# A change to a kernel

A Trainium2 kernel in Tile. Each change is traced through the code before it is run; then its result is given, and at the end why.

## The inputs

From the reference program:

~~~python
D_MODEL = 1024
BATCH = 1
SEQ = 2048
DEPTH = 1
D_MIX = D_MODEL
HEAD_DIM = 64
N_Q_HEADS = 8
N_KV_HEADS = 2
Q_PER_KV = N_Q_HEADS // N_KV_HEADS
D_ATTN = N_Q_HEADS * HEAD_DIM
D_CONV = D_MIX - D_ATTN
CONV_WIDTH = 31
WINDOW = 128
BLOCK = 128
N_BUCKETS = 32
MAX_EXACT = N_BUCKETS // 2
MAX_DISTANCE = 128
D_FF = int(math.ceil(8 * D_MODEL / 3 / 256) * 256)
EPS = 1e-6
D_Q = N_Q_HEADS * HEAD_DIM
D_KV = N_KV_HEADS * HEAD_DIM
D_IN = D_Q + 2 * D_KV + 2 * D_CONV
kernel_name = "hymba_conformer_swa_sink_hybrid"
_drawn_inputs = setup_inputs
def setup_inputs(seed: int = 0) -> dict:
    key = jax.random.key(seed)
    ks = jax.random.split(key, 20)
    f = jnp.float32
    nrm = lambda k, shp, sc: jax.random.normal(k, shp, f) * sc
    gain = lambda k, n: 1.0 + 0.05 * jax.random.normal(k, (n,), f)
    return {
        "x": jax.random.normal(ks[0], (BATCH, SEQ, D_MODEL), f),
        "mix_pre_g": gain(ks[1], D_MODEL),
        "mix_post_g": gain(ks[2], D_MODEL),
        "ffn_pre_g": gain(ks[3], D_MODEL),
        "ffn_post_g": gain(ks[4], D_MODEL),
        "w_in": nrm(ks[5], (D_MODEL, D_IN), D_MODEL ** -0.5),
        "conv_dw": nrm(ks[6], (CONV_WIDTH, D_CONV), CONV_WIDTH ** -0.5),
        "conv_dw_b": nrm(ks[7], (D_CONV,), 0.02),
        "conv_ln_g": gain(ks[8], D_CONV),
        "conv_ln_b": nrm(ks[9], (D_CONV,), 0.02),
        "w_conv_pw": nrm(ks[10], (D_CONV, D_CONV), D_CONV ** -0.5),
        "attn_sinks": nrm(ks[11], (N_Q_HEADS,), 0.5),
        "rel_bias": nrm(ks[12], (N_BUCKETS, N_Q_HEADS), 0.5),
        "w_out": nrm(ks[13], (D_MIX, D_MODEL), D_MIX ** -0.5),
        "w_gate": nrm(ks[14], (D_MODEL, D_FF), D_MODEL ** -0.5),
        "w_up": nrm(ks[15], (D_MODEL, D_FF), D_MODEL ** -0.5),
        "w_down": nrm(ks[16], (D_FF, D_MODEL), D_FF ** -0.5),
    }
def setup_inputs(seed=0):
    import zlib
    import numpy as np
    out = dict(_drawn_inputs(seed))
    spreads = {}
    factors = {'conv_ln_b': 3.676, 'attn_sinks': 8.0}
    for name, (base, spread) in spreads.items():
        noise = np.random.default_rng([zlib.crc32(name.encode()), seed]).standard_normal(out[name].shape)
        drawn = base * np.exp(spread * noise) if base else spread * noise
        out[name] = __import__('jax').numpy.asarray(drawn.astype(out[name].dtype))
    for name, factor in factors.items():
        out[name] = (out[name] * factor).astype(out[name].dtype)
    return out
~~~

## The kernel

This version passes the check below. Parts that the changes do not touch are left out, as marked.

~~~python
import math
from contextlib import ExitStack
import numpy as np
import concourse.bacc as bacc
import concourse.bass as bass
import concourse.tile as tile
from concourse import bass_utils, mybir
from concourse._compat import with_exitstack
from concourse.masks import make_identity
F32 = mybir.dt.float32
F32R = mybir.dt.float32r
BF16 = mybir.dt.bfloat16
I8 = mybir.dt.int8
I32 = mybir.dt.int32
AF = mybir.ActivationFunctionType
ALU = mybir.AluOpType
PSUM = bass.MemoryType.PSUM
DRAM = bass.MemoryType.DRAM
S = 2048
D = 1024
DFF = 2816
P = 128
T = 512
NT = S // T
KC = D // P
NF = DFF // P
TAPS = 31
HALO = TAPS - 1
EPS = 1e-6
NEG = -1e30
@with_exitstack
def layer_kernel(ctx, tc, x, xT, cols, rows, sinks, relb, onehot, w_in, w_four, w_pw, w_out, w_gate, w_up, w_down, out):
    nc = tc.nc
    ctx.enter_context(nc.allow_non_contiguous_dma(reason="broadcast and skewed constant loads"))
    cst = ctx.enter_context(tc.tile_pool(name="cst", bufs=1))
    sb = ctx.enter_context(tc.tile_pool(name="sb", bufs=1))
    ps = ctx.enter_context(tc.tile_pool(name="ps", bufs=1, space=PSUM))
    dr = ctx.enter_context(tc.tile_pool(name="dr", bufs=1, space=DRAM))
    uid = [0]
    lab = ["X0"]
    def nm(s):
        uid[0] += 1
        return f"{s}@{lab[0]}_{uid[0]}"
    BUFS = dict(x=4, p=4, wx=1, gb=2, hl=8, ql=4, chl=5, mid=4, mb=2, fa=4, at=2, fc=3, glu=2, g2=1, y2=1, yt=1, raw=2, w=6, vd=2)
    def t_(tag, shape, dt=F32):
        return sb.tile(list(shape), dt, tag=tag, name=nm(tag), bufs=BUFS[tag])
    def f4(tag, shape=(P, D)):
        return t_(tag, shape)
    def f2(tag, shape=(P, T)):
        return t_(tag, shape)
    def hl(tag):
        return t_(tag, (P, 2, T), F32R)
    def sm(n, dt=F32):
        kind = "A" if lab[0][0] == "G" else lab[0][0]
        return sb.tile([P, 8], dt, tag="sm" + kind, name=nm("sm"), bufs={"C": 8, "W": 4}.get(kind, 16))[:, 0:n]
    def bank(tag, bufs):
        return ps.tile([P, T], F32, tag=tag, name=nm(tag), bufs=bufs)
    mm = lambda: bank("mm", 4)
    tr = lambda: bank("tr", 3)
    ct = lambda: bank("ct", 1)
# ... lines 61 to 63 left out
    def dve(op):
        def emit(*args, **kw):
# ... lines 66 to 68 left out
            elif pace["main"] is not None and pace["main"] is not pace["tied"]:
                tc.add_manual_dep(
# ... lines 71 to 84 left out
    def mat(*args, **kw):
        r = nc.tensor.matmul(*args, **kw)
        if not inlane[0]:
            lead_pe[0] = r
        return r
    def tied(r):
        if lead_pe[0] is not None and lead_pe[0] is not r:
            after_first(lead_pe[0], r)
        return r
    later = []
    def defer(n, emit):
        later.append([n, emit])
    def run_later():
        for item in later:
            item[0] -= 1
        while later and later[0][0] <= 0:
            later.pop(0)[1]()
    def split_w(raw, tag, low=None, made=False, on_pool=True):
        w = tag if not isinstance(tag, str) else hl(tag)
        if made:
            nc.sync.dma_start(w[:, 1].bitcast(F32), low)
        act(w[:, 0], raw, AF.Copy)
        if not made:
            (ptt if on_pool else vtt)(w[:, 1], raw, w[:, 0].bitcast(F32), ALU.subtract)
            if low is not None:
                (nc.gpsimd if on_pool or lab[0][0] == "W" else nc.sync).dma_start(low, w[:, 1].bitcast(F32))
        return w
    def weight(src, low, made, raw=None, on_pool=True):
        if raw is None:
            raw = t_("raw", (P, 2, T))
            nc.sync.dma_start(raw, src)
        return [split_w(raw[:, n], "w", low[n], made, on_pool) for n in range(2)]
    def kweight(u, made, raw=None):
        hs = weight(w_in[u].rearrange("p (a b) -> p a b", a=2), lo_in[u], made, raw, False)
        return [(hs[k // 4][:, 0, (k % 4) * P : (k % 4 + 1) * P], hs[k // 4][:, 1, (k % 4) * P : (k % 4 + 1) * P]) for k in range(KC)]
    def rsqrt(ssq, n, mean_over, beside_taps=True):
        v = sm(n)
        y = sm(n)
        t = sm(n)
        vts(v, ssq, 1.0 / mean_over, EPS, ALU.mult, ALU.add)
        vts(y.bitcast(I32), v.bitcast(I32), 1, None, ALU.logical_shift_right)
        vts(y.bitcast(I32), y.bitcast(I32), -1, 0x5F3759DF, ALU.mult, ALU.add)
        for _ in range(3):
            if beside_taps:
                ptt(t, y, y, ALU.mult)
                ptt(t, t, v, ALU.mult)
                nc.gpsimd.tensor_scalar(t, t, -0.5, 1.5, ALU.mult, ALU.add)
                ptt(y, t, y, ALU.mult)
            else:
                vtt(t, y, y, ALU.mult)
                stt(t, v, -0.5, t, ALU.mult, ALU.mult)
                stt(y, t, 1.5, y, ALU.add, ALU.mult)
        return y
    def rsqrt_one(a, b, behind):
        v, y, w, vs = (sm(1) for _ in range(4))
        first = stt(v, a, EPS, b, ALU.add, ALU.add)
        if behind is not None:
            after_first(behind, first)
        vts(y.bitcast(I32), v.bitcast(I32), 1, None, ALU.logical_shift_right)
        vts(y.bitcast(I32), y.bitcast(I32), -1, 0x5F3759DF, ALU.mult, ALU.add)
        vts(vs, v, -(2.0**-13), None, ALU.mult)
        for f, d in ((v, -3.0), (v, -12.0), (vs, 3 * 2.0**-5)):
            stt(w, y, f, y, ALU.mult, ALU.mult)
            stt(y, w, d, y, ALU.add, ALU.mult)
        return y
    def after_first(first, r, how=mybir.DependencyClass.NoSync):
        tc.add_manual_dep(
            r.ins,
            first.ins.name,
            mybir.DependencyInfo(how, mybir.DependencyReason.DATA),
            reason="order",
        )
    def three(o, pairs, first=True, last=True):
        n = 3 * len(pairs)
        i = 0
        for (sh, sl), (mh, ml) in pairs:
            for a, b in ((sh, mh), (sh, ml), (sl, mh)):
                mat(o, a, b, start=first and i == 0, stop=last and i == n - 1)
                i += 1
    lo_in = dr.tile([2 * KC - 2, 2, P, T], F32, name="lo_in")
    lo_out = dr.tile([2, KC, P, T], F32, name="lo_out")
    ident = cst.tile([P, P], F32, name="ident")
    make_identity(nc, ident)
    NCOL = cols.shape[1]
    colt = cst.tile([P, NCOL], F32, name="colt")
    nc.sync.dma_start(colt, cols)
    junk = cst.tile([P, D], BF16, name="junk")
# ... lines 172 to 182 left out
    ones = cst.tile([P, 1], F32, name="ones")
# ... lines 184 to 192 left out
    lnh = cst.tile([P, 8], F32, name="lnh")
    vts(lnh, colt[:, 20:28], 0.5, None, ALU.mult)
    snk = cst.tile([P, 8], F32, name="snk")
    nc.sync.dma_start(snk, sinks.partition_broadcast(P))
    nsnk = cst.tile([P, 8], F32, name="nsnk")
    vts(nsnk, snk, -1.0, None, ALU.mult)
    mixT = dr.tile([KC, P, S], F32, name="mixT")
    h_scr = dr.tile([S, D], F32, name="h_scr")
    w_join = dr.tile([4, P, D], F32, name="w_join")
    neg = cst.tile([P, 1], F32, name="neg")
    nc.vector.memset(neg, NEG)
    upper = cst.tile([P, P], I8, name="upper")
# ... lines 205 to 208 left out
    kz = cst.tile([P, 2, P + T], F32R, name="kz")
    nc.gpsimd.memset(kz[:, :, 0:P].bitcast(F32), 0.0)
    vtok = cst.tile([P, 5, P], F32, name="vtok")
    glu_scr = dr.tile([4, P, S], F32, name="glu_scr")
    hn_scr = dr.tile([S, D], F32, name="hn_scr")
    y_scr = dr.tile([4, P, S], F32, name="y_scr")
# ... lines 215 to 217 left out
    def load_x(t):
        lab[0] = f"A{t}"
        xs = []
        for i in range(4):
            xt = f4("x", (P, 2, T))
            nc.sync.dma_start(xt, xT[2 * i : 2 * i + 2, :, t * T : (t + 1) * T].rearrange("c p t -> p c t"))
            xs.append(xt)
        started.add(f"x{t}")
        return [xs]
    rn = {}
    def row_norms(ts, tag):
        lab[0] = f"A{ts[0]}"
        n = 4 * len(ts)
        ssq = sm(n)
        for i in range(n):
            xt = f4(tag)
            r0 = ts[0] * T + i * P
            nc.sync.dma_start(xt, x[r0 : r0 + P])
            act(junk, xt, AF.Square, accum_out=ssq[:, i : i + 1])
        r = rsqrt(ssq, n, D)
        for j, t in enumerate(ts):
            rn[t] = r[:, 4 * j : 4 * j + 4]
    def sum_squares(t, xs):
        lab[0] = f"A{t}"
        acc = f2("gb")
        for i in range(4):
            sq = f4("wx", (P, 2, T))
            act(sq, xs[i], AF.Square)
            for j in range(2):
                if i == 0 and j == 0:
                    continue
                vtt(acc, sq[:, 0] if i == 0 else acc, sq[:, j], ALU.add)
        return acc
    def norm_x(t, xs, acc):
        lab[0] = f"A{t}"
        bank_of = mm if t else ct
# ... lines 254 to 287 left out
    def stage_a(t, hn, done_with, hooks, post=None):
        L = f"A{t}"
        lab[0] = L
        rb = None
        def proj(u, bank_of=mm):
            raw = None
            if post and u in (6, 7):
                if u == 6:
                    early_raw.append(t_("yt", (P, 2, 2, T)))
                raw = early_raw[0][:, u - 6]
                nc.sync.dma_start(raw, w_in[u].rearrange("p (a b) -> p a b", a=2))
            w = kweight(u, t > 0, raw)
            o = bank_of()
            for k in range(KC):
                three(o, [(w[k], (hn[k][:, 0], hn[k][:, 1]))], k == 0, k == KC - 1)
            return o
# ... lines 304 to 325 left out
        def step(u):
            if u in hooks:
                hooks[u]()
            lab[0] = L
# ... lines 330 to 411 left out
    def stage_b(t):
        L = f"B{t}"
        q = qs[t]
        def freed(r):
            done_.append(r)
# ... lines 417 to 474 left out
        def back(b):
# ... lines 476 to 482 left out
            for g in range(2):
# ... lines 484 to 488 left out
                for i in range(4):
                    nc.tensor.transpose(o[:, i * P : (i + 1) * P], pr[:, 4 * g + i], ident)
                freed(act(pg[:, 1], o, AF.Copy))
                if not first:
# ... lines 493 to 500 left out
                    )
                pt.append(pg)
                yield 0.9
            yield YP
            lab[0] = L
            o = tr()
            lead = None
            for kb in (1,) if first else (0, 1):
                for g in (1, 0):
                    sl = slice(64 * g, 64 * g + 64)
                    r = mat(o[sl], vtok[:, b + 1, sl] if kb else vd[:, sl], pt[g][:, kb], start=first or kb == 0, stop=kb == 1)
                    if lead is None:
                        lead = r
                        pq = tc.cur_priority
# ... lines 515 to 525 left out
        live = {}
        def scores():
            for b in range(4):
                yield from front(b)
                if 0 < b < 3:
                    yield from back(b - 1)
        def rest():
            yield from back(2)
            yield YC
            yield from back(3)
        return scores(), rest()
    def conv_in(t, c):
        n = T if t < 2 else 2 * T
        g = (t_("glu", (P, 544)) if t < 2 else t_("g2", (P, HALO + 2 * T)))[:, 0 : HALO + n]
        if t == 0:
            nc.vector.memset(g[:, 0:HALO], 0.0)
            nc.sync.dma_start(g[:, HALO:], glu_scr[c, :, 0:T])
        else:
            nc.sync.dma_start(g, glu_scr[c, :, t * T - HALO : t * T + n])
        y = f2("fc") if t < 2 and c % 2 else t_("y2", (P, 2 * T))[:, 0:n]
        vts(y, g[:, 0:n], dwh[:, c, 0:1], dwb[:, c : c + 1], ALU.mult, ALU.add)
        return g, y
    def turner(yts, ycs, bank_of):
        def turn(c):
            b = bank_of()
            for s in range(4):
                nc.tensor.transpose(b[:, s * P : (s + 1) * P], ycs[c][:, s * P : (s + 1) * P], ident)
            n = 4 // len(yts)
            for i, yt in enumerate(yts):
                act(yt[:, :, c * P : (c + 1) * P], b[:, i * n * P : (i + 1) * n * P].rearrange("p (s c) -> p s c", c=P), AF.Copy)
        return turn
    def stage_taps(t):
        L = f"C{t}"
        n = T if t < 2 else 2 * T
        for c in range(4):
            while f"g{t if t < 2 else 3}{c}" not in started:
                yield None
            lab[0] = L
            g, y = conv_in(t, c)
            for j in range(1, TAPS):
                stt(y, g[:, j : j + n], dwh[:, c, j : j + 1], y, ALU.mult, ALU.add)
                yield 0.68 if t < 2 else 1.28
                lab[0] = L
            nc.sync.dma_start(y_scr[c, :, t * T : t * T + n], y)
            yield 0.68
    def stage_tail(t, bank_of=ct, sink=None, held=lambda c: False):
        L = f"C{t}"
        lab[0] = L
        if sink:
            yts = [t_("mid", (P, 2, 4 * P)) for _ in range(2)]
        else:
            yts = [t_("yt", (P, 4, 4 * P))]
        ycs = []
        turn = turner(yts, ycs, bank_of)
        ahead, step_, rest_, back_ = PACE[t > 1]
        def load(c):
            lab[0] = L
            if c < 4:
                ycs.append(f2("at" if sink else "fc"))
                nc.sync.dma_start(ycs[c], y_scr[c, :, t * T : (t + 1) * T])
        if ahead:
            load(0)
            yield ahead
        for c in range(4):
            load(c + 1 if ahead else c)
            turn(c)
            yield step_
        lab[0] = L
        rows_ = [yt[:, s] for yt in yts for s in range(yt.shape[1])]
        mv = sm(8).rearrange("p (s a) -> p s a", a=2)
        for s in range(4):
            st = sm(6)
            nc.vector.bn_stats(st, rows_[s])
            nc.vector.bn_aggr(mv[:, s], st)
        r = rsqrt(mv[:, :, 1], 4, 1.0, False)
        nmr = sm(4)
        stt(nmr, mv[:, :, 0], -1.0, r, ALU.mult, ALU.mult)
        yield rest_
        lab[0] = L
        for s in range(4):
            act(rows_[s], rows_[s], AF.Identity, scale=r[:, s : s + 1], bias=nmr[:, s : s + 1])
        for c in range(4):
            b = bank_of()
            for s in range(4):
                nc.tensor.transpose(b[:, s * P : (s + 1) * P], rows_[s][:, c * P : (c + 1) * P], ident)
            th = f2("fc")
            act(th, b, AF.Tanh, scale=lnh[:, c : c + 1], bias=lnh[:, 4 + c : 5 + c])
            v = f2("fc")
            act(v, b, AF.Identity, scale=ln_g[:, c : c + 1], bias=ln_b[:, c : c + 1])
            stt(v, th, 1.0, v, ALU.add, ALU.mult)
            nc.sync.dma_start(mixT[4 + c, :, t * T : (t + 1) * T], v)
            started.add(f"v{t}{c}")
            while held(c):
                yield None
            if sink:
                sink(c, v)
            yield back_
            lab[0] = L
    spare = []
    def spare_tile():
        if not spare:
            spare.append(t_("mb", (P, 2, T)))
        return spare[0]
    def stage_join():
# ... lines 630 to 633 left out
        def load(i):
            if i < len(srcs):
                lab[0] = "J0"
                raws[i] = spare_tile() if i % 2 else f4("wx", (P, 2, T))
                nc.sync.dma_start(raws[i], srcs[i])
        load(0)
# ... lines 640 to 642 left out
        for k in range(4):
            for n in range(2):
                lab[0] = "J0"
                right.append(split_w(raws[k][:, n], "mid" if k < 2 else "chl", on_pool=False))
            yield JS
            load(k + 2)
            yield JS
        for mp in range(2):
# ... lines 651 to 654 left out
            for m in range(2):
                for n in range(2):
                    lab[0] = "J0"
                    o = ct()
                    three(o, [((left[m][:, 0, k], left[m][:, 1, k]), (right[2 * k + n][:, 0], right[2 * k + n][:, 1])) for k in range(4)])
                    z = f2("fa")
# ... lines 661 to 665 left out
    def stage_x():
        lab[0] = "X0"
        rel = cst.tile([32, 8], F32, name="rel")
# ... lines 669 to 675 left out
        b_scr = dr.tile([8, 2 * P], F32, name="b_scr")
# ... lines 677 to 695 left out
    def ss(s):
        return slice((s % 4) * P, (s % 4 + 1) * P)
    def block_half(acc, units, n, first, L, bank_of, s0=0):
        cs = slice(n * T, (n + 1) * T)
        for i in range(len(acc)):
            s = i + s0
            lab[0] = L
            o = bank_of()
            three(o, [((a[s // 4][:, 0, ss(s)], a[s // 4][:, 1, ss(s)]), (w[:, 0], w[:, 1])) for a, w in units])
            if first:
                act(acc[i][:, cs], o, AF.Copy)
            else:
                vtt(acc[i][:, cs], acc[i][:, cs], o, ALU.add)
            yield 0.65 * len(units)
    def load_gb(row):
        gb = []
        for n in range(2):
            t = f2("gb")
            nc.sync.dma_start(t, rows[row, n * T : (n + 1) * T].partition_broadcast(P))
            gb.append(t)
        return gb
    def post_scale(acc, gb, r):
        for n in range(2):
            cs = slice(n * T, (n + 1) * T)
            tied(stt(acc[:, cs], acc[:, cs], r, gb[n], ALU.mult, ALU.mult))
    def stage_w(w, spill, G, atag, htag, mtag, bank_of, norm=None):
        L = f"W{w}"
        lab[0] = L
        acc = [f4(atag) for _ in range(4)]
        def operand(m):
            a = hl(htag)
            act(a[:, 0], m, AF.Copy)
            vtt(a[:, 1], m, a[:, 0].bitcast(F32), ALU.subtract)
            return [a]
        def acts(gi, ms=None):
            return [operand(m) for m in ms or load(gi)]
        stage = spare_tile() if w == 1 else None
        def load(gi):
            ms = []
            pair_ = stage if w else t_("wx", (P, 2, T)) if gi == 0 else None
            for c in range(G * gi, G * gi + G):
                ms.append(pair_[:, c % 2] if pair_ is not None else f2(mtag))
                nc.sync.dma_start(ms[-1], mixT[c, :, w * T : (w + 1) * T])
            return ms
# ... lines 740 to 744 left out
        for gi in range(KC // G):
            aa = nxt
            for n in range(2):
                lab[0] = L
                more = gi + 1 < KC // G
                if n == 0 and more:
                    if G * gi + G == 4:
                        ld.until(f"C{w}")
                        lab[0] = L
                    rows_next = load(gi + 1)
# ... lines 755 to 757 left out
                ws = weight(src[:, :, n * T : (n + 1) * T].rearrange("c p t -> p c t"),
                            lo_out[n, 2 * gi : 2 * gi + 2], w > 0, on_pool=False)
                yield from block_half(acc, list(zip(aa, ws)), n, gi == 0, L, bank_of)
        last = norm_w(w, spill, acc, mtag)
        if norm:
            norm(last)
        else:
            yield from last
    def row_sums(ws, ma):
        n0, n1 = [slice(w * T, (w + 1) * T) for w in ws]
        def sums(c, a22):
            lab[0] = f"W{ws[0]}"
            a, b = [t_("chl", (P, 2, T)) for _ in range(2)]
            nc.sync.dma_start(a, mixT[c::4, :, n0].rearrange("j p t -> p j t"))
            nc.sync.dma_start(b[:, 0], mixT[c, :, n1])
            (a11, a12), (a21, s3) = [(t[:, 0], t[:, 1]) for t in (a, b)]
            for to, o, p_, op, q_ in ((1, s3, a11, ALU.subtract, a21), (2, a21, a21, ALU.add, a22),
                                      (0, a11, a21, ALU.subtract, a11), (3, a12, a12, ALU.subtract, a11)):
                vtt(o, p_, q_, op)
                nc.sync.dma_start(ma[to, c], o)
        return sums
    def stage_v(ws, ma, mb_, accs, gbs):
        L = f"W{ws[0]}"
# ... lines 781 to 783 left out
        steps = [(ty, c) for ty in range(7) for c in range(4)]
        rawa, rawb, opsd = {}, {}, {}
        def left(ty, c):
            if ty < 2:
                return mixT[4 * ty + c : 4 * ty + c + 2, :, cols_[0]]
            if ty == 4:
                return mixT[4 + c : 6 + c, :, cols_[1]]
            return ma[{2: 0, 3: 1, 5: 2, 6: 3}[ty], c : c + 2]
        def right(ty, c):
            if ty in (0, 1, 6):
                return (w_join if ty else w_out)[c : c + 2, :, n1 if ty == 6 else n0]
            return mb_[{2: 1, 3: 2, 4: 3, 5: 0}[ty], c : c + 2]
        def load(h):
            if 2 * h < len(steps):
                lab[0] = L
                rb = t_("raw", (P, 2, T))
                nc.sync.dma_start(rb, right(*steps[2 * h]).rearrange("j p t -> p j t"))
                ra = (t_("g2", (P, HALO + 2 * T)) if h % 2 else t_("y2", (P, 2 * T)))[:, 0 : 2 * T].rearrange("p (j t) -> p j t", j=2)
                nc.sync.dma_start(ra, left(*steps[2 * h]).rearrange("j p t -> p j t"))
                for j in range(2):
                    rawa[2 * h + j], rawb[2 * h + j] = ra[:, j], rb[:, j]
        def split(i):
            if i < len(steps):
                lab[0] = L
                b = split_f(rawb[i], hl("w"))
                lo(rawb.pop(i), b, False)
                a = split_f(rawa[i], hl("ql"))
                lo(rawa.pop(i), a, False)
                opsd[i] = a, b
        def after(ty, b):
            lab[0] = L
            o = banks[b]
            (c11, c12), (c21, c22) = [(acc[b][:, n0], acc[b][:, n1]) for acc in accs]
            u1, u2 = c21, c12
            if ty == 0:
                act(u1, o, AF.Copy)
            elif ty == 1:
                nc.vector.tensor_copy(c11, o)
                act(o, u1, AF.Copy)
            elif ty == 2:
# ... lines 824 to 830 left out
                vtt(c22, c22, o, ALU.add)
            else:
                act(c12, o, AF.Copy)
        def begin():
            load(0)
            load(1)
            yield 8.0
            for i in range(3):
                split(i)
                yield 1.0
        def go():
            load(2)
            yield 3.0
            lab[0] = L
            banks.extend([tr(), tr(), tr(), ct()])
            for acc, tag in zip(accs, ("mid", "chl")):
                acc += [f4(tag) for _ in range(4)]
            for i, (ty, c) in enumerate(steps):
                split(i + 3)
                if i % 2 == 0:
                    load(i // 2 + 3)
                if i == len(steps) - 4:
                    lab[0] = L
                    gbs.extend(load_gb(0))
                for b in range(4):
                    lab[0] = L
                    a, w = opsd[i]
                    ah, al = a[:, 0, ss(b)], a[:, 1, ss(b)]
                    for z, (p_, q_) in enumerate(((ah, w[:, 0]), (ah, w[:, 1]), (al, w[:, 0]))):
                        mat(banks[b], p_, q_, start=i == 0 and z == 0, stop=c == 3 and z == 2, skip_group_check=True)
                    if c == 3:
                        after(ty, b)
                    yield 0.69
                del opsd[i]
        return begin(), go()
    def norm_w(w, spill, acc, mtag, gb=None):
        L = f"W{w}"
        lab[0] = L
        gb = gb or load_gb(0)
        ssq = sm(4)
        xts = []
        if w > 1:
            for s in range(4):
                xts.append(f4("w"))
                nc.sync.dma_start(xts[s], x[w * T + s * P : w * T + (s + 1) * P])
        for s in range(4):
            act(junk, acc[s], AF.Square, accum_out=ssq[:, s : s + 1])
            yield 0.5
            lab[0] = L
        r = rsqrt(ssq, 4, D, False)
        yield 3
        lab[0] = L
        ssq2 = sm(4)
        for s in range(4):
            lab[0] = L
            post_scale(acc[s], gb, r[:, s : s + 1])
            r0 = w * T + s * P
            if xts:
                vtt(acc[s], xts[s], acc[s], ALU.add)
            elif s == (2 if mtag == "fa" else 0):
                xt = f4("wx")
                nc.sync.dma_start(xt, x[r0 : r0 + P])
                vtt(acc[s], xt, acc[s], ALU.add)
            else:
                for n in range(2):
                    cs = slice(n * T, (n + 1) * T)
                    xt = f2(mtag if s == 1 else "fa")
                    nc.sync.dma_start(xt, x[r0 : r0 + P, cs])
                    vtt(acc[s][:, cs], xt, acc[s][:, cs], ALU.add)
            nc.sync.dma_start(h_scr[r0 : r0 + P], acc[s])
            act(junk, acc[s], AF.Square, accum_out=ssq2[:, s : s + 1])
            if s == 2:
                flags.add("root")
            yield 5.0 if w < 2 else 3.5
        lab[0] = L
        r2 = rsqrt(ssq2, 4, D, False)
        yield 3
        flags.discard("root")
        lab[0] = L
        for s in range(4):
            act(acc[s], acc[s], AF.Copy, scale=r2[:, s : s + 1])
        if spill:
            yield 2.0
            lab[0] = L
            for s in range(4):
                r0 = w * T + s * P
                nc.sync.dma_start(hn_scr[r0 : r0 + P], acc[s])
        yield 0.1
        hns[w] = acc
    hns = {}
    def load_cols(w, k, tag):
        t = f2(tag, (P, 4, P))
        nc.sync.dma_start(t, hn_scr[w * T : (w + 1) * T, k * P : (k + 1) * P].rearrange("(s p) c -> p s c", p=P))
        return t
    def split_f(x, w):
        act(w[:, 0], x, AF.Copy)
        return w
    def lo(x, w, on_pool):
        (ptt if on_pool else vtt)(w[:, 1], x, w[:, 0].bitcast(F32), ALU.subtract)
    OPTAG = {
        0: dict(B11=["x"] * 4, B21=["hl"] * 4, T1=["mid", "mid", "mb", "mb"], T2=["ql"] * 4, T3=["p"] * 4,
                T4=["yt", "yt", "mid", "mid"], B22=["hl"] * 4),
        2: dict(B11=["ql"] * 4, B21=["mid"] * 4, T1=["hl"] * 4, T2=["hl"] * 4, T3=["x"] * 4,
                T4=["yt", "yt", "mb", "mb"], B22=["p"] * 4),
    }
    COLTAG = {0: ["fc", "at", "fc", "at"], 2: ["fc", "at", "fc", "at"]}
    def turned(w, k, bank_of, tag):
        c = load_cols(w, k, tag)
        b = bank_of()
        for s in range(4):
            nc.tensor.transpose(b[:, s * P : (s + 1) * P], c[:, s], ident)
        return b
    def op_tile(ws, ops, n, k, spare):
        tag = OPTAG[ws[0]][n][k]
        if tag == "yt":
            if "yt" not in spare:
                spare["yt"] = t_("yt", (P, 2, 2, T), F32R)
            w = spare["yt"][:, k]
        else:
            w = hl(tag)
        ops.setdefault(n, []).append(w)
        return w
    def stage_h_plain(ws, ops, n, off):
        L = f"H{ws[0]}"
        for k in range(4):
            lab[0] = L
            b = turned(ws[0], k + off, tr if ws[0] else ct, COLTAG[ws[0]][k] if ws[0] else "fa")
            u = (t_("g2", (P, HALO + 2 * T)) if k % 2 else t_("y2", (P, 2 * T)))[:, 0:T] if ws[0] else t_("chl", (P, 2, T))[:, 0]
            act(u, b, AF.Copy, scale=g_ffn[:, k + off : k + off + 1])
            nc.scalar.dma_start(hT[ws[0] // 2][k + off], u)
            o = op_tile(ws, ops, n, k, {})
            act(o[:, 0], u, AF.Copy)
            lo(u, o, False)
            yield 2.0
    def stage_h_sums(ws, ops):
        L = f"H{ws[0]}"
        spare = {}
        for k in range(4):
            lab[0] = L
            ct_ = COLTAG[ws[0]]
            g1, g2 = g_ffn[:, k : k + 1], g_ffn[:, k + 4 : k + 5]
            own = t_("chl", (P, 2, T))
            nc.sync.dma_start(own, hT[ws[0] // 2][k :: 4].rearrange("j p t -> p j t"))
            own = own[:, 0], own[:, 1]
            b12 = turned(ws[1], k, tr, ct_[2])
            b22 = turned(ws[1], k + 4, tr, ct_[3])
            r = t_("chl", (P, 2, T))
            t = t_("chl", (P, 2, T))
            act(r[:, 1], b12, AF.Copy, scale=g1)
            b = op_tile(ws, ops, "B22", k, spare)
            act(b[:, 0], b22, AF.Copy, scale=g2)
            yield 1.5
            lab[0] = L
            stt(r[:, 0], b12, g1, own[0], ALU.mult, ALU.subtract)
            stt(t[:, 0], b22, g2, r[:, 0], ALU.mult, ALU.subtract)
            stt(r[:, 1], b22, g2, r[:, 1], ALU.mult, ALU.subtract)
            stt(b[:, 1], b22, g2, b[:, 0].bitcast(F32), ALU.mult, ALU.subtract)
            vtt(t[:, 1], own[1], t[:, 0], ALU.subtract)
            yield 3
            for n, x in (("T1", r[:, 0]), ("T2", t[:, 0]), ("T3", r[:, 1]), ("T4", t[:, 1])):
                lab[0] = L
                o = op_tile(ws, ops, n, k, spare)
                act(o[:, 0], x, AF.Copy)
                lo(x, o, False)
                yield 0.8
    STEPS = [("A", "A11", "B11"), ("C", "S1", "T1"), ("B", "S2", "T2"), ("A", "A12", "B21"),
             ("B", "S3", "T3"), ("C", "S4", "B22"), ("B", "A22", "T4")]
    MATS = [(src, pr) for pr in range(NF // 2) for src in (w_gate, w_up)]
    def product(o, w, op, first):
        n = 0
        for k in range(4):
            ks = slice(k * P, (k + 1) * P)
            for a, b in ((0, 0), (0, 1), (1, 0)):
                mat(o, w[:, a, ks], op[k][:, b], start=first and n == 0, stop=n == 11, skip_group_check=not first)
                n += 1
    def stage_pre(ws, ops, mid, keep):
        PRE, two = PRES[ws[0]], TWO[ws[0]]
        L = f"F{ws[0]}"
# ... lines 1009 to 1012 left out
        def load(q):
            if q < len(seq) and q % 2 == 0:
                lab[0] = L
                m, half = seq[q]
                raw = t_("raw", (P, 2, T))
                for j in range(2):
                    src, pr = MATS[m + j]
                    nc.sync.dma_start(raw[:, j], src[2 * pr][:, half * T : (half + 1) * T])
                    raws[q + j] = raw[:, j]
        def stored(q):
            return q == len(seq) or q < len(seq) and seq[q][1] and seq[q][0] < two
        def fetch(q):
            if stored(q):
                lab[0] = L
                kept[q] = f2("gb")
                nc.sync.dma_start(kept[q], keep[seq[q][0] if q < len(seq) else 0])
        def split(q):
            if q < len(seq):
                lab[0] = L
                raw = raws.pop(q)
                wops[q] = split_f(raw, hl("w"))
                lo(raw, wops[q], False)
        def seed(q):
            if q < len(seq) and stored(q):
                lab[0] = L
                seeded[seq[q][0]] = mm()
                act(seeded[seq[q][0]], kept.pop(q), AF.Copy)
# ... lines 1040 to 1074 left out
    def stage_p1(ws, ops, mid, keep):
        PRE = PRES[ws[0]]
        L = f"F{ws[0]}"
# ... lines 1078 to 1082 left out
        def loads(m):
            if m < len(MATS):
                lab[0] = L
                src, pr = MATS[m]
                r0 = t_("raw", (P, 2, T))
                nc.sync.dma_start(r0, src[2 * pr].rearrange("p (a b) -> p a b", a=2))
                r1 = t_("chl", (P, 2, T))
                nc.sync.dma_start(r1, src[2 * pr + 1].rearrange("p (a b) -> p a b", a=2))
                raws[m] = dict(A11=r0[:, 0], A12=r0[:, 1], A21=r1[:, 0], A22=r1[:, 1])
        def sums(m):
            if m < len(MATS):
                lab[0] = L
                r = raws[m]
                s12 = t_("chl", (P, 2, T))
                r["S1"], r["S2"] = s12[:, 0], s12[:, 1]
                vtt(r["S1"], r["A21"], r["A22"], ALU.add)
                vtt(r["S2"], r["S1"], r["A11"], ALU.subtract)
                s34 = t_("chl", (P, 2, T))
                r["S3"], r["S4"] = s34[:, 0], s34[:, 1]
                vtt(r["S3"], r["A11"], r["A21"], ALU.subtract)
                vtt(r["S4"], r["A12"], r["S2"], ALU.subtract)
        wops = {}
        kept = {}
        def split(q):
            if q < len(todo):
                m, j, i, n = todo[q]
                lab[0] = L
                wops[q] = split_f(raws[m][STEPS[i][1]], hl("w"))
                lo(raws[m][STEPS[i][1]], wops[q], ws[0] and i in POOL_LO)
        def fetch(m):
            if m < PRE:
                lab[0] = L
                kept[m] = t_("glu", (P, 544))[:, 0:T]
                nc.sync.dma_start(kept[m], keep[m])
# ... lines 1117 to 1206 left out
    def quarters(lo_, hi_):
        return [w[:, n * T : (n + 1) * T] for w in (lo_, hi_) for n in range(2)]
    def finish(L, gb, jobs, pool=True):
        lab[0] = L
        n_ = len(jobs)
        ssq = sm(4)
        for j, (rows_, halves) in enumerate(jobs):
# ... lines 1214 to 1220 left out
        for j, (rows_, halves) in enumerate(jobs):
# ... lines 1222 to 1229 left out
    def stage_p2(ws, am, td, last=False):
        L = f"G{ws[0]}"
# ... lines 1232 to 1235 left out
        rawa, rawb, opsd = {}, {}, {}
        LAST = 6 if last else 0
        nn = len(steps) - LAST
        def source(ty, pr):
            if ty in (0, 1, 6):
                n = ty == 6
                return w_down[2 * pr + (ty > 0), :, n * T : (n + 1) * T]
            return td[{2: 1, 3: 2, 4: 3, 5: 0}[ty], pr]
# ... lines 1244 to 1261 left out
        def split(i):
            if i < len(steps):
                lab[0] = L
                b = split_f(rawb[i], hl(("ql" if i >= len(steps) - 4 else "w") if last else "hl"))
                lo(rawb.pop(i), b, False)
                if last and i == len(steps) - 2:
                    rest.append(t_("yt", (P, 2, 2, T), F32R))
                a = split_f(rawa[i], rest[0][:, i % 2] if last and i >= len(steps) - 2 else hl("hl"))
                lo(rawa.pop(i), a, False)
                opsd[i] = a, b
        def chain(i, b, start, stop):
            a, w = opsd[i]
            ah, al = a[:, 0, ss(b)], a[:, 1, ss(b)]
            for z, (p_, q_) in enumerate(((ah, w[:, 0]), (ah, w[:, 1]), (al, w[:, 0]))):
                mat(banks[b], p_, q_, start=start and z == 0, stop=stop and z == 2, skip_group_check=True)
        kept = {}
        def home(name, tag, b):
            if (name, b // 2) not in kept:
                kept[name, b // 2] = f4(tag, (P, 2, T))
            return kept[name, b // 2][:, b % 2]
        def copy(b, o, src):
            if b % 2:
                act(o, src, AF.Copy)
            else:
                nc.vector.tensor_copy(o, src)
        sse = sm(4) if last else None
        gbs = []
        def rows_of(b, odd):
            r0 = ws[odd] * T + b * P
            return slice(r0, r0 + P)
        def scale_even(h):
            for b in (2 * h, 2 * h + 1):
                lab[0] = L
                c = home("c11", "x", b)
                act(junk[:, 0:T], c, AF.Square, scale=D**-0.5, accum_out=sse[:, b : b + 1])
                ptt(c, c, gbs[0], ALU.mult)
                yield 4.0
# ... lines 1299 to 1336 left out
        N = 3 if last else 2
# ... lines 1338 to 1382 left out
    clk = [0.0]
    def since(lane, name, dt):
        return name in lane.done and clk[0] >= lane.done[name] + dt
    class Lane:
        def __init__(self, rate, lag):
            self.lag = lag
            self.rate = rate
            self.rates = {}
            self.items = []
            self.credit = 0.0
            self.done = {}
            self.hold = lambda: False
        def add(self, name, gen, needs=None):
            self.items.append((name, gen, needs))
        def pump(self, dt):
# ... lines 1398 to 1400 left out
            while self.items and self.credit > 0:
# ... lines 1402 to 1418 left out
                inlane[0] = False
        def until(self, name):
            while name not in self.done:
                assert self.items, name
                n, gen, needs = self.items[0]
                assert not needs or needs(), n
                was = inlane[0]
                inlane[0] = True
                for c in gen:
                    assert c is not None
                inlane[0] = was
                self.done[n] = clk[0]
                self.items.pop(0)
    RC0, RC1, RC2, RC3, RW0, RW, RB, LC = 0.7, 1.1, 0.35, 0.9, 1.7, 1.25, 0.8, 100
    TAPS0 = 6
    NWARM = 9
    FILL = (1, 1, 1, 0, 0, 0, 0, 0)
    CS = 10
    YC = 3
    YP = 1.5
    PACE = (0, 0.5, 12, 2), (9.0, 2.5, 14, 3.5)
    RT = 0.47
    NS = 12
    AHEAD = 3
    PRES = {0: 20, 2: 16}
    TWO = {0: 0, 2: 0}
    POOL_LO = (3, 6)
    PRE_S0, PRE_S2 = 22, 16
    H1, H2, H3, H4 = 0, 4, 7, 11
    NH = 24
    EARLY = 12
    JL, JS = 10, 2
    lb = Lane(RB, 0)
    lc = Lane(RC0, LC)
    lw = Lane(RW0, 0)
    lf = Lane(1.2, 0)
    lh = Lane(1.2, 0)
# ... lines 1456 to 1458 left out
    lh.rates = {"N1": 1.2, "S0": 0.9, "B11.2": 0.8, "S2": 0.9}
    lc.rates = {"T0": RC0, "T1": RC1, "T2": RC2}
    lw.rates = {"W0": RW0, "V0": 2.0, "C2": 1.0, "V": RW}
    ld.rates = {"C3": 1.0}
    def run(gen):
        for c in gen:
            clk[0] += c
            for lane in lanes:
                lane.pump(c)
    def mark(gen, name):
        for c in gen:
            yield c
            started.add(name)
    lb.add("X", stage_x(), lambda: "x1" in started)
    lw.add("W0", stage_w(0, True, 2, "x", "hl", "fa", mm), lambda: "A3" in started and "J" in ld.done)
    TGA = [["hl"] * 8, ["mid"] * 4 + ["chl"] * 4, ["hl"] * 8, ["mid"] * 4 + ["hl"] * 4]
    xa = {}
    warm = ct()
    for _ in range(NWARM):
        mat(warm[:, 0:P], ident, ident, start=True, stop=True)
    hn_a = {0: split_x(0, x0, None, range(KC))}
    for t in range(3):
        lc.add(f"T{t}", stage_taps(t))
    ld.add("J", stage_join(), lambda: "A2" in started)
    for t in range(2):
        ld.add(f"C{t}", stage_tail(t), lambda t=t: since(lc, f"T{t}", CS))
    for t in range(NT):
        hooks = {}
        if t + 1 < NT:
            def h1(t=t + 1):
                xa[t] = load_x(t)
            def h3(t=t + 1):
                xa[t][2] = next(xa[t][2])
            def h4(t=t + 1):
                hn_a[t] = split_x(t, xa[t][0], xa[t][2], range(4))
            def pair_of(i, t=t + 1):
                hn_a.setdefault(t, [])
                hn_a[t] += split_x(t, xa[t][0], xa[t][2], range(2 * i, 2 * i + 2))
            def h0(t=t + 1):
                row_norms([t] if t == 1 else [2, 3], "p" if t == 1 else "hl")
            def h2(t=t + 1):
                xa[t] += [rn[t], norm_x(t, xa[t][0], rn[t])]
                next(xa[t][2])
# ... lines 1502 to 1507 left out
            if t < 2:
                hooks.update({(9 if t == 0 else 8) + i: lambda i=i, f=pair_of: f(i) for i in range(4)})
        run(mark(stage_a(t, hn_a[t], (lambda n: lb.until(f"{n}{t-1}")) if t else (lambda n: None), hooks,
                         None if t else norm_x(0, x0, sum_squares(0, x0))), f"A{t}"))
        for n, part in zip((f"S{t}", f"B{t}"), stage_b(t)):
            lb.add(n, part)
        if t == 2:
            hn_a[t + 1] += split_x(t + 1, xa[t + 1][0], xa[t + 1][2], range(4, KC))
    lw.until("W0")
    mids = [dr.tile([7, NF // 2, P, T], F32, name=f"mids{i}") for i in range(2)]
    hT = [dr.tile([KC, P, T], F32, name=f"hT{i}") for i in range(2)]
    td = dr.tile([4, NF // 2, P, T], F32, name="td")
    keeps = [dr.tile([PRES[2 * i], P, T], F32, name=f"keeps{i}") for i in range(2)]
    ws, ops = (0, 1), {}
    for n, off in (("B11", 0), ("B21", 4)):
        lh.add(n + ".0", stage_h_plain(ws, ops, n, off), lambda: since(lw, "W0", NH))
    run(stage_w(1, True, 2, "mid", "hl", "fc", mm, norm=lambda g: lh.add("N1", g)))
    lc.rates["T2"] = RC3
    lc.hold = lambda: "root" in flags or f"P0.{PRE_S0}" in started and "S0" not in lh.done
    lh.add("S0", stage_h_sums(ws, ops), lambda: f"P0.{PRE_S0}" in started and "B3" in lb.done)
    run(stage_pre(ws, ops, mids[0], keeps[0]))
    vs = [dr.tile([4, 4, P, T], F32, name=f"vs{i}") for i in range(2)]
    todo = [(quarters(w_down[2 * i], w_down[2 * i + 1]), td, i) for i in range(NF // 2)]
    todo += [(quarters(w_out[i], w_join[i]), vs[1], i) for i in range(4)]
    lt.add("TS", stage_tsums(todo, "G0"))
    lc.rates["T2"] = RC2
    run(stage_p1(ws, ops, mids[0], keeps[0]))
    lt.until("TS")
    ws, ops = (2, 3), {}
    accs, gbv = ([], []), []
    over = lambda: since(lc, "T2", CS)
    v0, v1 = stage_v(ws, *vs, accs, gbv)
    lw.add("V0", v0, over)
    lw.add("C2", stage_tail(2))
    ld.add("C3", stage_tail(3, tr, row_sums(ws, vs[0]), lambda c: f"v2{c}" not in started), over)
    lw.add("V", v1, lambda: "C3" in ld.done)
    for w in ws:
        lw.add(f"N{w}", norm_w(w, True, accs[w - 2], None, gbv))
    lh.add("B11.2", stage_h_plain(ws, ops, "B11", 0), lambda: since(lw, "N2", NS))
    lh.add("B21.2", stage_h_plain(ws, ops, "B21", 4))
    run(stage_p2((0, 1), mids[0], td))
    lw.until("N3")
    lh.add("S2", stage_h_sums(ws, ops), lambda: f"P2.{PRE_S2}" in started and since(lw, "N3", NS))
    run(stage_pre(ws, ops, mids[1], keeps[1]))
    lf.until("E0.3")
    run(stage_p1(ws, ops, mids[1], keeps[1]))
    run(stage_p2(ws, mids[1], td, True))
def _bucket_onehot():
    d = np.arange(P)
    df = np.maximum(d, 1).astype(np.float32)
    large = 16 + (np.log(df / np.float32(16)) / np.float32(math.log(8)) * np.float32(16)).astype(np.int32)
    bucket = np.where(d < 16, d, np.minimum(large, 31))
    oh = np.zeros((32, 2 * P), np.float32)
    i = np.arange(2 * P - 1)
    oh[bucket[(P - 1 - i) % P], i] = 1.0
    return oh
def kernel(x, mix_pre_g, mix_post_g, ffn_pre_g, ffn_post_g, w_in, conv_dw, conv_dw_b,
           conv_ln_g, conv_ln_b, w_conv_pw, attn_sinks, rel_bias, w_out,
           w_gate, w_up, w_down):
    f = lambda a: np.asarray(a)
    cc = np.ascontiguousarray
    col = lambda a, n: f(a).reshape(n, P).T
    cols = cc(np.concatenate([
        col(mix_pre_g, 8), col(ffn_pre_g, 8), col(conv_dw_b, 4), col(conv_ln_g, 4), col(conv_ln_b, 4),
# ... lines 1572 to 1577 left out
    units += [512 + ar, 640 + ar]
    pair = lambda i: np.concatenate([64 * i + np.arange(64), 64 * (4 + i) + np.arange(64)])
    units += [pair(i) for i in range(4)]
    wi = f(w_in)[:, np.concatenate(units)]
    def kblocks(w):
        n = w.shape[1] // P
        return cc(w.reshape(-1, P, n, P).transpose(2, 1, 0, 3).reshape(n, P, -1))
# ... lines 1585 to 1603 left out
    aps = [nc.dram_tensor(n, a.shape, F32, kind="ExternalInput").ap() for n, a in args]
    out = nc.dram_tensor("out", (S, D), F32, kind="ExternalOutput").ap()
    with tile.TileContext(nc, schedule_with_timeline_sim=True) as tc:
        layer_kernel(tc, *aps, out)
    nc.finalize()
# ... lines 1609 to 1611 left out
~~~

## The check

Each version is built for the chip and then run in the instruction-level simulator with its race detector on. The run must end, and the outputs must be finite and agree with the reference within bounds. A version can fail by a data race, a semaphore race, a deadlock, NaN or inf, wrong values, a read of memory that it has not written, or a refusal by the build. The simulator fills memory that was never written with NaN and refuses most reads of bytes that still belong to an earlier tile. Tile gives a tile its slot at its first write; tiles of one tag take their slots in the order in which the code first writes them, while other ready work may be reordered; a deadlock over slots is found when the kernel is built.

## Change 1, to the kernel above

~~~diff
--- before.py
+++ after.py
@@ -572,7 +572,7 @@
         L = f"C{t}"
         lab[0] = L
         if sink:
-            yts = [t_("mid", (P, 2, 4 * P)) for _ in range(2)]
+            yts = [t_("w", (P, 2, 4 * P)) for _ in range(2)]
         else:
             yts = [t_("yt", (P, 4, 4 * P))]
         ycs = []
@@ -805,7 +805,7 @@
         def split(i):
             if i < len(steps):
                 lab[0] = L
-                b = split_f(rawb[i], hl("w"))
+                b = split_f(rawb[i], hl("mid"))
                 lo(rawb.pop(i), b, False)
                 a = split_f(rawa[i], hl("ql"))
                 lo(rawa.pop(i), a, False)
@@ -843,7 +843,7 @@
             yield 3.0
             lab[0] = L
             banks.extend([tr(), tr(), tr(), ct()])
-            for acc, tag in zip(accs, ("mid", "chl")):
+            for acc, tag in zip(accs, ("w", "chl")):
                 acc += [f4(tag) for _ in range(4)]
             for i, (ty, c) in enumerate(steps):
                 split(i + 3)
@@ -869,10 +869,12 @@
         gb = gb or load_gb(0)
         ssq = sm(4)
         xts = []
-        if w > 1:
-            for s in range(4):
-                xts.append(f4("w"))
+        def row(s):
+            if w > 1 and s < 4:
+                xts.append(f4("w" if w == 2 and s > 1 else "raw"))
                 nc.sync.dma_start(xts[s], x[w * T + s * P : w * T + (s + 1) * P])
+        for s in range(4 if w == 2 else 2):
+            row(s)
         for s in range(4):
             act(junk, acc[s], AF.Square, accum_out=ssq[:, s : s + 1])
             yield 0.5
@@ -887,6 +889,7 @@
             r0 = w * T + s * P
             if xts:
                 vtt(acc[s], xts[s], acc[s], ALU.add)
+                row(len(xts))
             elif s == (2 if mtag == "fa" else 0):
                 xt = f4("wx")
                 nc.sync.dma_start(xt, x[r0 : r0 + P])
@@ -901,7 +904,7 @@
             act(junk, acc[s], AF.Square, accum_out=ssq2[:, s : s + 1])
             if s == 2:
                 flags.add("root")
-            yield 5.0 if w < 2 else 3.5
+            yield 3.5 if w == 2 else 5.0
         lab[0] = L
         r2 = rsqrt(ssq2, 4, D, False)
         yield 3
@@ -934,11 +937,11 @@
                 T4=["yt", "yt", "mb", "mb"], B22=["p"] * 4),
     }
     COLTAG = {0: ["fc", "at", "fc", "at"], 2: ["fc", "at", "fc", "at"]}
-    def turned(w, k, bank_of, tag):
-        c = load_cols(w, k, tag)
+    def turned(w, k, bank_of, tag, rows_=None):
+        c = load_cols(w, k, tag) if rows_ is None else None
         b = bank_of()
         for s in range(4):
-            nc.tensor.transpose(b[:, s * P : (s + 1) * P], c[:, s], ident)
+            nc.tensor.transpose(b[:, s * P : (s + 1) * P], c[:, s] if c is not None else rows_[s][:, k * P : (k + 1) * P], ident)
         return b
     def op_tile(ws, ops, n, k, spare):
         tag = OPTAG[ws[0]][n][k]
@@ -954,7 +957,7 @@
         L = f"H{ws[0]}"
         for k in range(4):
             lab[0] = L
-            b = turned(ws[0], k + off, tr if ws[0] else ct, COLTAG[ws[0]][k] if ws[0] else "fa")
+            b = turned(ws[0], k + off, tr if ws[0] else ct, "fa", hns[ws[0]] if ws[0] else None)
             u = (t_("g2", (P, HALO + 2 * T)) if k % 2 else t_("y2", (P, 2 * T)))[:, 0:T] if ws[0] else t_("chl", (P, 2, T))[:, 0]
             act(u, b, AF.Copy, scale=g_ffn[:, k + off : k + off + 1])
             nc.scalar.dma_start(hT[ws[0] // 2][k + off], u)
@@ -1542,11 +1545,12 @@
     ld.add("C3", stage_tail(3, tr, row_sums(ws, vs[0]), lambda c: f"v2{c}" not in started), over)
     lw.add("V", v1, lambda: "C3" in ld.done)
     for w in ws:
-        lw.add(f"N{w}", norm_w(w, True, accs[w - 2], None, gbv))
-    lh.add("B11.2", stage_h_plain(ws, ops, "B11", 0), lambda: since(lw, "N2", NS))
+        lw.add(f"N{w}", norm_w(w, w == 3, accs[w - 2], None, gbv))
+    lh.add("B11.2", stage_h_plain(ws, ops, "B11", 0), lambda: since(lw, "N2", 1))
     lh.add("B21.2", stage_h_plain(ws, ops, "B21", 4))
     run(stage_p2((0, 1), mids[0], td))
     lw.until("N3")
+    lh.until("B21.2")
     lh.add("S2", stage_h_sums(ws, ops), lambda: f"P2.{PRE_S2}" in started and since(lw, "N3", NS))
     run(stage_pre(ws, ops, mids[1], keeps[1]))
     lf.until("E0.3")
~~~

### Trace

1. Hunks in diff order.
- H1, `stage_tail` with `sink` (C3 only): two `yts` tiles move from tag "mid" (4 slots) to "w" (6 slots), shape (P,2,512) fp32.
- H2, `stage_v.split`: right operand `b` moves from "w" to "mid".
- H3, `go`: `accs[0]` (four [P,1024] tiles, window 2) moves from "mid" to "w"; `accs[1]` stays in "chl".
- H4, `norm_w`: new `row(s)`. Window 2 preloads rows 0,1 into "raw" and rows 2,3 into "w"; window 3 preloads rows 0,1 into "raw" (2 slots).
- H5: `row(len(xts))` after each residual add.
- H6: window 3 yields 5.0 instead of 3.5.
- H7, `turned`: optional `rows_`, transposed from SBUF instead of loaded from `hn_scr`.
- H8, `stage_h_plain`: passes `hns[2]` for ws=(2,3); tag "fa" otherwise.
- H9: `spill` only for w=3; B11.2 starts 1 clock unit after N2 instead of 12; `lh.until("B21.2")` added.

2. Space. Every moved tile is 1024 × 4 = 4096 bytes per partition, the size "w", "mid" and "raw" already hold through `hl` and `t_("raw", (P, 2, T))`. `BUFS` is unchanged, so SBUF use is unchanged.

3. H1, tag "w" before V. Lane order is `lw`: V0, C2, V, N2, N3, with C3 on `ld` and V gated by `"C3" in ld.done`. `begin` no longer takes "w" tiles, so C3's two `yts` are the only ones in this phase. Main `stage_p2((0,1), ..., last=False)` splits into `hl("hl")` for both operands, so it takes none. Earlier "w" operands of `stage_p1` were emitted with their matmuls before `lt.until("TS")`. Both `yts` are last read by C3's second round of transposes. The count is 2 of 6.

4. H2, tag "mid" with 4 slots: does the look-ahead fit? `begin` writes b0, b1, b2. Trip i=0 emits `split(3)`, then reads b0: 4 live. Trip i=1 emits `split(4)`, which needs b0's slot; b0's matmuls were emitted in trip 0 and need only a0, b0 and the banks. Trip i=13 writes b16 into the slot of b12, read in trip 12. Trip 24 writes b27; trips 25 to 27 fail `i < len(steps)`. The `a` operand in "ql", also 4 slots, has the identical live range, indices i to i+3. Could a blocked ScalarE copy hold up what frees it? At i=4, `split(7)` needs b3's matmuls of trip 3, and the `after(0, b)` copies of trip 3 are emitted before it, so no later ScalarE work is needed.

5. Previous holders of "mid". In `OPTAG[0]`, T1 and T4 use "mid" and are read by `stage_p1` (0,1), fully emitted before V0 is added. Some parts of `stage_p1` and `stage_p2` that could take "mid" or "w" tiles are left out; the printed `home("c11", "x", b)` uses "x". With H1 and H3, C3's `yts` and `accs[0]` have left "mid", so b0..b2 do not compete with them. B21.2 takes four "mid" tiles (`B21=["mid"] * 4`) after V, when b24..b27 are read out. Before the change those slots waited for window 2's spill; now they are free earlier.

6. H3, `accs[0]` in "w". First writes: `after(0, b)` writes `c21`, a tile of `accs[1]`; `after(1, b)` writes `c11`, a tile of `accs[0]`, at trip i=7. By then `yts` are released: 4 live. N2 adds `xts[2]` and `xts[3]`: 6 of 6. These two are freed by `vtt(acc[s], xts[s], acc[s], ALU.add)` at s=2,3. No seventh tile is requested in that span by printed lines, since N3 uses only "raw".

7. H4 and H5, window 2. `range(4)` loads rows 0..3, so `len(xts)` is 4 and `row(4)` fails `s < 4` on every trip. The "raw" slots were last held by `rb` of h=12,13; `load(14)` fails 28 < 28. Those tiles are read by `split(24..27)`, all emitted inside V. Rows are r0 = 1024 + 128s, matching `xts[s]`.

8. Window 3. Preload gives `xts[0]`, `xts[1]`, in slots freed by N2's adds at s=0,1. After the add at s=0, `row(2)` appends `xts[2]` (rows 1792..1919) into the slot just read; after s=1, `row(3)` loads rows 1920..2047; at s=2 and s=3 `row(4)` is empty. Each tile is written before its add is emitted. For w<2 `xts` stays empty and `row(0)`, `row(1)` do nothing.

9. Does main `stage_p2` (0,1) also take "raw" tiles during N2 and N3? Its loader is left out. If it held one across N2's span, with both slots pinned until the adds at s=0,1, a later load would wait on those adds. The adds depend on `accs`, `gbv` and `rsqrt` on VectorE, not on main matmuls by data, though they share engine queues with main work. The printed lines show no cycle.

10. H7 and H8, values. Old: `c[p, s, col] = hn_scr[w*T + s*P + p, k*P + col]`, which the spill filled from `acc[s][p, k*P + col]`. New: `rows_[s][:, k*P:(k+1)*P]` is that element directly, after `act(acc[s], acc[s], AF.Copy, scale=r2...)`. With off 0 and 4, columns run 0..1023. The operand is fp32 SBUF, 128 partitions, transposed into a PSUM bank, the same form as `rows_[s][:, c * P : (c + 1) * P]` in `stage_tail`. Tile tracks the read after the ScalarE write. `hns[2]` exists in time: `hns[w] = acc` runs as the generator ends, before `lw.done["N2"]` is set, and `since(lw, "N2", 1)` requires that entry.

11. H9, dropped spill. Who reads `hn_scr` rows 1024..1535? Only `load_cols` reads it in printed code: `stage_h_plain` now skips it for w=2, and `stage_h_sums` uses `ws[1]` = 3, which still spills. `finish` and the tail of `stage_p2` are left out; the residual they need is in `h_scr`, still written. The removed waits are spill-after-scale and load-after-spill, both replaced by the direct dependency in step 10.

12. Longer life of `accs[0]`. The four "w" tiles are now live until B21.2's last transpose at k=3. `stage_pre` (2,3) takes `hl("w")` tiles; with only 2 free slots and matmuls queued ahead of those transposes, a cycle could form. `lh.until("B21.2")` emits all readers before `run(stage_pre(...))`, which closes it. Can `until` trip `assert not needs or needs()`? B11.2 needs the clock at N2's finish + 1. If N2 finished only inside `lw.until("N3")`, the clock would not advance. The old gate of 12 units had to be met for B11 operands to exist for `stage_pre`, but the lines there are left out, so this is not proven. N2's pacing against the omitted main yields cannot be counted.

13. B11.2 needs "ql" (free after V), "g2" and "y2" (`ra` read out by `split(27)`) and "tr" banks (three, released after `after(6, b)`). All these holders end in V, which precedes N2. Starting earlier puts its transposes among main matmuls on TensorE, each waiting on N2's scale.

14. Weighing. No fault is certain. The possible ones: a slot cycle on "w" or "raw" through unseen loaders in `stage_p2` (steps 6, 9), and the lane assertion (step 12). The riskiest new access is the transpose of `hns[2]` from "w" slots held into the next phase, closed by `lh.until("B21.2")`. The forecast is a pass, with deadlock the main alternative.

Verdict before the run: it passes the check (chance of passing: 66 in 100).

### Result

The version passed the check. It also gave the right result on a Trainium2 chip.

## Why change 1 passed

A near version deadlocked:

~~~text
DeadlockException: Deadlock detected!
Tile wx@G0_2031_11983 (needed by I-11984, InstDMACopy from kernel.py::1226) is waiting for a slot of tag 'wx' of pool 'sb' (bufs=1); all of that tag's slots are held by wx@G0_2030_11973.
Tile raw@W2_1733_10121 (needed by I-10122, InstDMACopy from kernel.py::800) is waiting for a slot of tag 'raw' of pool 'sb' (bufs=2); all of that tag's slots are held by raw@W2_1572_9389, raw@W2_1713_10079.
Tile mid@C3_1575_9394 (needed by I-9452, InstActivation from kernel.py::555) is waiting for a slot of tag 'mid' of pool 'sb' (bufs=4); all of that tag's slots are held by mid@C3_1574_9393, mid@W2_1577_9403, mid@W2_1579_9412, mid@W2_1581_9418.
[cut]
~~~

From that version to this one:

~~~diff
--- before.py
+++ after.py
@@ -573,5 +573,5 @@
         lab[0] = L
         if sink:
-            yts = [t_("mid", (P, 2, 4 * P)) for _ in range(2)]
+            yts = [t_("w", (P, 2, 4 * P)) for _ in range(2)]
         else:
             yts = [t_("yt", (P, 4, 4 * P))]
@@ -1551,4 +1551,5 @@
     run(stage_p2((0, 1), mids[0], td))
     lw.until("N3")
+    lh.until("B21.2")
     lh.add("S2", stage_h_sums(ws, ops), lambda: f"P2.{PRE_S2}" in started and since(lw, "N3", NS))
     run(stage_pre(ws, ops, mids[1], keeps[1]))
~~~

The tightest place is tag "mid", `mid=4` in `BUFS`. The change moves the right operands there (`split_f(rawb[i], hl("mid"))`), and `begin` writes three of them. V0 and C3 both start on `over`, and the matmuls that free those three come only in V, gated by `"C3" in ld.done`. The protecting line is `yts = [t_("w", (P, 2, 4 * P)) for _ in range(2)]`: C3 takes 2 of 6 "w" slots.

The near version left `yts` in "mid": 3 + 2 = 5 tiles for 4 slots. The message shows it: `mid@C3_1575_9394` waits while `mid@C3_1574_9393` and three W2 tiles hold every slot. The waiting InstActivation is likely the copy in `turn`, which must fill both `yts` before its "tr" bank is free, and V's banks come behind C3's in that tag. The "raw" wait likely follows, since `split(3)` also needs a "mid" slot; the "wx" wait is likely downstream too.

The rule comes from the check's description and the message: a tile gets its slot at its first write, so `yts`, created first, still lose to the operands. The original kernel also had `yts` in "mid", safe because the operands used "w" and `accs[0]` was first written after C3. The chip run of this version was right.

The trace in hindsight. Step 5 decided it: with `yts` and `accs[0]` out of "mid", "b0..b2 do not compete with them"; step 3 counted 2 of 6 in "w" and step 4 counted 4 of 4 in "mid". The trace never formed the sum 3 + 2 = 5 against 4, and step 14 ranked another access as riskiest; whether that one fails unguarded is not run in isolation. Steps 5, 6, 9, 11 and 13 rested partly on left-out lines, and step 12 left the pacing uncounted. The pass settles those doubts: no slot cycle on "w" or "raw", no tripped lane assertion, no unseen reader of the unspilled `hn_scr` rows.

To carry over. When a change moves tiles between pool tags, count against `bufs` the tiles that concurrently started stages hold in each tag, including look-ahead operands whose readers are gated on the other stage finishing. Order them by first write, not by creation.
